# A change to a kernel

A Trainium2 kernel in Tile. Each change is traced through the code before it is run; then its result is given, and at the end why.

## The inputs

From the reference program:

~~~python
D_MODEL = 1024
BATCH = 1
SEQ = 1024
DEPTH = 2
N_EVEN = (DEPTH + 1) // 2
N_ODD = DEPTH // 2
HGRN_DIM = D_MODEL // 2
HGRN_HEAD_DIM = 128
HGRN_HEADS = HGRN_DIM // HGRN_HEAD_DIM
HGRN_CHUNK = 64
S5_DIM = D_MODEL - HGRN_DIM
S5_GROUP = 16
S5_GROUPS = S5_DIM // S5_GROUP
S5_STATE = 64
S5_DT_MIN = 1e-3
S5_DT_MAX = 1e-1
EVEN_IN = 4 * HGRN_DIM + S5_DIM
MLA_HEADS = 8
MLA_Q_RANK = 384
MLA_KV_RANK = 256
MLA_NOPE = 128
MLA_ROPE = 64
MLA_V = 128
MLA_QK = MLA_NOPE + MLA_ROPE
ODD_IN = MLA_Q_RANK + MLA_KV_RANK + MLA_ROPE
ROPE_THETA = 10000.0
Q_BLOCK = 128
D_FF = 2816
CONV_W = 3
EPS = 1e-6
kernel_name = "hybrid_hgrn2_s5_mla_convffn"
~~~

The reference program's inputs, by name, type and shape:

~~~text
x: float32 [1, 1024, 1024]
positions: int32 [1, 1024]
norm_mix_g: float32 [2, 1024]
norm_ffn_g: float32 [2, 1024]
final_norm_g: float32 [1024]
even_w_in: float32 [1, 1024, 2560]
hgrn_lb_logits: float32 [2, 512]
hgrn_norm_g: float32 [1, 512]
s5_a_re: float32 [1, 32, 64]
s5_a_im: float32 [1, 32, 64]
s5_log_dt: float32 [1, 32]
s5_b_re: float32 [1, 32, 64, 16]
s5_b_im: float32 [1, 32, 64, 16]
s5_c_re: float32 [1, 32, 16, 64]
s5_c_im: float32 [1, 32, 16, 64]
s5_d: float32 [1, 512]
s5_w_glu: float32 [1, 512, 512]
s5_b_glu: float32 [1, 512]
even_w_out: float32 [1, 1024, 1024]
odd_w_in: float32 [1, 1024, 704]
mla_q_norm_g: float32 [1, 384]
mla_w_uq: float32 [1, 384, 1536]
mla_kv_norm_g: float32 [1, 256]
mla_w_ukv: float32 [1, 256, 2048]
odd_w_out: float32 [1, 1024, 1024]
ffn_w_in: float32 [2, 1024, 5632]
ffn_conv_w: float32 [2, 3, 2816]
ffn_conv_b: float32 [2, 2816]
ffn_w_out: float32 [2, 2816, 1024]
~~~

## The kernel

This version passes the check below. Parts that the changes do not touch are left out, as marked.

~~~python
import math
from contextlib import ExitStack, contextmanager
import numpy as np
import concourse.bacc as bacc
import concourse.bass as bass
import concourse.tile as tile
from concourse import mybir
from concourse.bass_utils import run_bass_kernel_spmd
from concourse.masks import make_identity
F32 = mybir.dt.float32
F32R = mybir.dt.float32r
BF16 = mybir.dt.bfloat16
# ... lines 13 to 16 left out
P = 128
D = 1024
S = 1024
HALF = 512
KD = D // P
TB = HALF // P
FF = 2816
NF = FF // P
EPS = 1e-6
HG = 512
HEADS = 4
S5C = 8
NCH = S // S5C
GROUPS, STATE, GH = 32, 64, 16
GB = 4
# ... lines 32 to 37 stand in the diff
ROUND = 12582912.0
class Trunk:
    def __init__(self, ctx, tc, a, out):
        self.ctx, self.tc, self.nc, self.a, self.out = ctx, tc, tc.nc, a, out
        pool = lambda **k: ctx.enter_context(tc.tile_pool(reuse_waits="tile", **k))
        self.const = pool(name="const", bufs=1)
        self.big = pool(name="big", bufs=7)
        self.small = pool(name="small", bufs=2)
        self.constants()
    @contextmanager
    def weights(self, bufs):
        with self.tc.tile_pool(name="w", bufs=2, reuse_waits="tile") as self.w:
            self.wb = bufs
            yield
    @contextmanager
    def psum(self, **banks):
        with self.tc.tile_pool(name="ps", bufs=1, space=bass.MemoryType.PSUM, reuse_waits="tile") as self.ps:
            self.banks = banks
            yield
    def slot(self, tag, shape, dtype=F32, name="slot"):
        bufs = {"h": 2, "hn": 2, "g": 3}[tag]
        return self.big.tile(shape, dtype, tag=tag, name=name, bufs=bufs)
    def bank(self, name="bank", tag="mm"):
        return self.ps.tile([P, HALF], F32, tag=tag, name=name, bufs=self.banks[tag])
    def constants(self):
        nc, c = self.nc, self.const
        self.ident = c.tile([P, P], F32, name="ident")
        make_identity(nc, self.ident)
        self.ident16 = c.tile([P, P], BF16, name="ident16")
        nc.vector.tensor_copy(self.ident16, self.ident)
        mask = c.tile([P, P], F32, name="mask")
        nc.gpsimd.memset(mask, 0.0)
# ... lines 70 to 74 left out
    def split(self, hi, lo, src, scale=None):
        nc = self.nc
        if scale is None:
            nc.scalar.activation(hi, src, AF.Copy)
            nc.vector.tensor_tensor(out=lo, in0=src, in1=hi.bitcast(F32), op=ALU.subtract)
        else:
            if isinstance(scale, float):
                nc.scalar.activation(hi, src, AF.Copy, scale=scale)
            else:
                nc.scalar.activation(hi, src, AF.Identity, scale=scale)
            nc.vector.scalar_tensor_tensor(
                out=lo, in0=src, scalar=scale, in1=hi.bitcast(F32), op0=ALU.mult, op1=ALU.subtract
            )
    def weight(self, src):
        nc = self.nc
        if len(src.shape) == 4:
            _, k, h, c = src.shape
            n = h * c
            view = lambda t: t[:, : k * n].rearrange("p (k h c) -> p k h c", k=k, h=h)
        else:
            _, k, n = src.shape
            view = lambda t: t[:, : k * n].rearrange("p (k n) -> p k n", k=k)
        raw = self.w.tile([P, 1024], F32, tag="raw", name="raw", bufs=2 if self.wb < 5 else 3)
        hi = self.w.tile([P, 1024], F32R, tag="whi", name="whi", bufs=self.wb)
        lo = self.w.tile([P, 1024], F32R, tag="wlo", name="wlo", bufs=self.wb)
        if len(src.shape) == 4:
            for i in range(k):
                nc.sync.dma_start(out=view(raw)[:, i], in_=src[:, i])
        else:
            nc.sync.dma_start(out=view(raw), in_=src)
        self.split(hi[:, : k * n], lo[:, : k * n], raw[:, : k * n])
        v = lambda t: t[:, : k * n].rearrange("p (k n) -> p k n", k=k)
        return v(hi), v(lo)
    def mm3(self, out, l, r, start, stop):
        mm = self.nc.tensor.matmul
        mm(out, l[0], r[0], start=start, stop=False)
        mm(out, l[0], r[1], start=False, stop=False)
        mm(out, l[1], r[0], start=False, stop=stop)
    def rstd(self, ss, n, width, tag="v"):
        nc, sm = self.nc, self.small
        v = sm.tile([P, 16], F32, tag=tag, name="v")[:, :width]
        i = sm.tile([P, 16], I32, tag=tag + "i", name="vi")[:, :width]
        y = sm.tile([P, 16], F32, tag=tag + "y", name="vy")[:, :width]
        t = sm.tile([P, 16], F32, tag=tag + "t", name="vt")[:, :width]
        nc.vector.tensor_scalar(out=v, in0=ss, scalar1=1.0 / n, scalar2=EPS, op0=ALU.mult, op1=ALU.add)
        nc.vector.tensor_scalar(
            out=i, in0=v.bitcast(I32), scalar1=1, scalar2=None, op0=ALU.logical_shift_right
        )
        nc.vector.tensor_scalar(
            out=y.bitcast(I32), in0=i, scalar1=-1, scalar2=0x5F375A86, op0=ALU.mult, op1=ALU.add
        )
        for _ in range(3):
            nc.vector.tensor_tensor(out=t, in0=y, in1=y, op=ALU.mult)
            nc.vector.scalar_tensor_tensor(out=t, in0=t, scalar=-0.5, in1=v, op0=ALU.mult, op1=ALU.mult)
            nc.vector.scalar_tensor_tensor(out=y, in0=t, scalar=1.5, in1=y, op0=ALU.add, op1=ALU.mult)
        return y
    def gain(self, row):
        t = self.w.tile([P, D], F32, tag="gain", name="gain", bufs=1)
        self.nc.sync.dma_start(out=t, in_=row.to_broadcast([P, D]))
        return t
    def norm_rows(self, h, g, batch=4, tags=("hn", "hn")):
        nc = self.nc
        hi = self.slot(tags[0], [P, KD, HALF], F32R, name="hn_hi")
        lo = self.slot(tags[1], [P, KD, HALF], F32R, name="hn_lo")
        ss = self.small.tile([P, TB], F32, tag="ss", name="ss")
        for b0 in range(0, TB, batch):
            xs = []
            for t in range(b0, b0 + batch):
                junk = self.small.tile([P, D], F32, tag="xn", name="junk")
                nc.scalar.activation(junk, h[:, t], AF.Square, accum_out=ss[:, t:t + 1])
            r = self.rstd(ss[:, b0:b0 + batch], D, batch)
            for t in range(b0, b0 + batch):
                xn = self.small.tile([P, D], F32, tag="xn", name="xn")
# ... lines 148 to 150 left out
                for q in range(2):
                    ps = self.bank(name="tps", tag="t")
# ... lines 153 to 156 left out
                    dst = lambda x: x[:, 4 * q:4 * q + 4, t * P:(t + 1) * P]
# ... lines 158 to 160 left out
        V = self.nc.vector
# ... lines 162 to 165 left out
        V.tensor_scalar(out=r, in0=x, scalar1=-88.0, scalar2=88.7, op0=ALU.max, op1=ALU.min)
        V.tensor_scalar(out=k, in0=r, scalar1=1.0 / math.log(2.0), scalar2=ROUND, op0=ALU.mult, op1=ALU.add)
        V.tensor_scalar(out=k, in0=k, scalar1=ROUND, scalar2=None, op0=ALU.subtract)
# ... lines 169 to 171 left out
        V.tensor_scalar(out=dst, in0=r, scalar1=1.0 / 5040.0, scalar2=None, op0=ALU.mult)
        for c in (1 / 720.0, 1 / 120.0, 1 / 24.0, 1 / 6.0, 0.5, 1.0):
            V.scalar_tensor_tensor(out=dst, in0=dst, scalar=c, in1=r, op0=ALU.add, op1=ALU.mult)
        V.tensor_scalar(out=k, in0=k, scalar1=127.0, scalar2=8388608.0, op0=ALU.add, op1=ALU.mult)
        V.tensor_copy(i, k)
        V.scalar_tensor_tensor(out=dst, in0=dst, scalar=1.0, in1=i.bitcast(F32), op0=ALU.add, op1=ALU.mult)
    def cmul(self, outr, outi, ar, ai, br, bi, t):
        V = self.nc.vector
        V.tensor_tensor(out=outr, in0=ar, in1=br, op=ALU.mult)
        V.tensor_tensor(out=t, in0=ai, in1=bi, op=ALU.mult)
        V.tensor_tensor(out=outr, in0=outr, in1=t, op=ALU.subtract)
        V.tensor_tensor(out=outi, in0=ar, in1=bi, op=ALU.mult)
        V.tensor_tensor(out=t, in0=ai, in1=br, op=ALU.mult)
        V.tensor_tensor(out=outi, in0=outi, in1=t, op=ALU.add)
    def turn_rows(self, src, rows, cols, name):
        ps = self.bank(name=name, tag="t")
        self.nc.tensor.transpose(ps[:cols, :rows], src, self.ident[:rows, :rows])
        return ps[:cols, :rows]
    def s5_setup(self, sp, setup_pool):
        nc, a = self.nc, self.a
        V = nc.vector
        G, H = GROUPS, GH
        st = {}
# ... lines 195 to 203 left out
        st.update(turn=turn, quarter=quarter)
        with setup_pool() as tp:
            tmp = lambda shape, name: tp.tile(shape, F32, name=name, bufs=1)
            cols = {}
            for name in ("a_re", "a_im"):
                rows = tmp([G, P], name + "_rows")
# ... lines 210 to 216 left out
            dt, mag, ang, n, sin, cos, t = (tmp([P, G], x) for x in ("dt", "mag", "ang5", "n5", "sin5", "cos5", "t5"))
# ... lines 218 to 238 left out
            for k in (1, 2, 4):
                lo, hi = slice(1, k + 1), slice(k + 1, 2 * k + 1)
# ... lines 241 to 266 left out
            wide = [P, G, H]
# ... lines 268 to 276 left out
            for dst, order, sc in ((z1, ("c_re", "c_im"), neg), (z2, ("c_im", "c_re"), -1.0)):
                rows = tp.tile([P, 4, P], F32, tag="crows", name="crows", bufs=1)
# ... lines 279 to 300 left out
    def s5_block(self, sp, st, b, u_dram, z_dram, zT):
        nc = self.nc
        V = nc.vector
        gs = slice(GB * b, GB * (b + 1))
        L = S5C
# ... lines 306 to 308 left out
        m, half = b // 2, b % 2
# ... lines 310 to 328 left out
        ps = self.bank(name="abps", tag="s5")
# ... lines 330 to 350 left out
        V.tensor_tensor(out=ks[:, :, :GH], in0=ks[:, :, :GH], in1=dd, op=ALU.add)
# ... lines 352 to 362 left out
        V.tensor_scalar(out=n, in0=f, scalar1=ROUND, scalar2=ROUND, op0=ALU.add, op1=ALU.subtract)
        V.tensor_tensor(out=f, in0=f, in1=n, op=ALU.subtract)
        sinE = t_(shape3, "sinE")
        nc.scalar.activation(sinE, f, AF.Sin, scale=st["turn"])
# ... lines 367 to 369 left out
        lps = self.bank(name="lsps", tag="s5")
# ... lines 371 to 380 left out
        V.tensor_tensor(out=loc, in0=loc, in1=cosE, op=ALU.mult)
        V.tensor_tensor(out=locs, in0=locs, in1=sinE, op=ALU.mult)
        V.tensor_tensor(out=loc, in0=loc, in1=locs, op=ALU.add)
# ... lines 384 to 390 left out
        V.tensor_tensor(out=w, in0=w, in1=cosE, op=ALU.mult)
        V.tensor_tensor(out=ws, in0=ws, in1=sinE, op=ALU.mult)
        s = t_(shape3, "s")
        V.memset(s[:, :, 0], 0.0)
        V.tensor_tensor(out=s[:, :, 1:], in0=w[:, :, :NCH - 1], in1=ws[:, :, :NCH - 1], op=ALU.subtract)
# ... lines 396 to 402 left out
        V.tensor_scalar(out=q, in0=q, scalar1=0.044715, scalar2=1.0, op0=ALU.mult, op1=ALU.add)
        V.tensor_tensor(out=q, in0=q, in1=y, op=ALU.mult)
        nc.scalar.activation(q, q, AF.Tanh, scale=math.sqrt(2 / math.pi))
        V.scalar_tensor_tensor(out=z, in0=q, scalar=1.0, in1=y, op0=ALU.add, op1=ALU.mult)
# ... lines 407 to 415 left out
        V = nc.vector
        t_ = lambda name: hp.tile([P, HALF], F32, tag="hm", name=name, bufs=6)
        f = t_("f")
        nc.scalar.activation(f, fps, AF.Tanh, scale=0.5)
# ... lines 420 to 422 left out
        V.tensor_scalar(out=kd, in0=f, scalar1=-1.0, scalar2=1.0, op0=ALU.mult, op1=ALU.add)
        V.tensor_copy(d1[:, ::64], f[:, ::64])
        V.memset(f[:, ::64], 0.0)
        V.tensor_tensor_scan(out=e1, data0=f, data1=d1, initial=0.0, op0=ALU.mult, op1=ALU.add)
# ... lines 427 to 429 left out
        V.tensor_tensor(out=kd, in0=kd, in1=inv, op=ALU.mult)
    def hgrn_head(self, hp, hd, kd, qd, el, v, state, first):
        nc = self.nc
        V = nc.vector
# ... lines 434 to 440 left out
        V.tensor_tensor(out=fk[:, 0::2], in0=el[:, 0::2], in1=el[:, 1::2], op=ALU.mult)
# ... lines 442 to 444 left out
        wide = [P, 8, 64]
        V.tensor_tensor(out=c8(qp), in0=c8(qd), in1=fq.unsqueeze(2).to_broadcast(wide), op=ALU.mult)
        V.tensor_tensor(out=c8(k2), in0=c8(kd), in1=fk.unsqueeze(2).to_broadcast(wide), op=ALU.mult)
        aps, tps = self.bank(name="attps", tag="t"), self.bank(name="k2ps", tag="t")
        mm = nc.tensor.matmul
# ... lines 450 to 455 left out
        att, kn = t_("att"), t_("kn2")
# ... lines 457 to 465 left out
        st = t_("st")
        ops = self.bank(name="ohps", tag="t")
# ... lines 468 to 483 left out
        V = nc.vector
        ss = hp.tile([P, TB * HEADS], F32, tag="hss", name="hss")
# ... lines 486 to 491 left out
        V.tensor_tensor(out=v, in0=v, in1=g, op=ALU.mult)
        vv = v.rearrange("p n (h d) -> p (n h) d", d=P)
        V.tensor_tensor(out=vv, in0=vv, in1=r.unsqueeze(2).to_broadcast([P, TB * HEADS, P]), op=ALU.mult)
        for hd in range(HEADS):
# ... lines 496 to 515 left out
        acc = [self.bank(name="tt") for _ in range(TB)]
        for k0 in range(0, KD, 2):
# ... lines 518 to 527 left out
    def even(self, x, hp, s5_pool, y_pool):
        nc, tc, a = self.nc, self.tc, self.a
        V = nc.vector
        w = a["even_w_in"][0]
        g_row = self.gain(a["norm_mix_g"][0:1])
        with tc.high_priority():
            hn = [self.norm_rows(x[0], g_row, batch=1)]
# ... lines 535 to 538 left out
        for m0 in range(0, 4, 2):
            for half in range(2):
                cs = slice(half * 64, half * 64 + 64)
# ... lines 542 to 552 left out
        V.tensor_tensor(out=mx[:, 0], in0=lg[:, 0], in1=lg[:, 1], op=ALU.max)
        V.tensor_tensor(out=lg, in0=lg, in1=mx.to_broadcast([P, 2, HEADS]), op=ALU.subtract)
        self.exp(e, lg, hp, "le")
        V.tensor_tensor(out=lbA, in0=e[:, 0], in1=e[:, 1], op=ALU.add)
        V.reciprocal(lbA, lbA)
        V.tensor_tensor(out=lbB, in0=e[:, 0], in1=lbA, op=ALU.mult)
        V.tensor_scalar(out=lbA, in0=lbB, scalar1=-0.5, scalar2=0.5, op0=ALU.mult, op1=ALU.add)
        V.tensor_tensor(out=lbB, in0=lbB, in1=lbA, op=ALU.add)
# ... lines 561 to 564 left out
        with s5_pool("s5") as tables:
            st = self.s5_setup(tables, lambda: s5_pool("s5_setup"))
            with s5_pool("s5_work") as sp:
# ... lines 568 to 574 left out
                def project(half, step):
# ... lines 576 to 583 left out
                    for h0 in range(0, HEADS, 2):
                        def gates(m, ps):
                            hd = h0 + m
                            el[half, hd] = hp.tile([P, 8], F32, tag="el", name="el", bufs=8)
# ... lines 588 to 613 left out
        with y_pool() as yp:
# ... lines 615 to 622 left out
            for half in range(2):
                hb = self.load_rows(half)
                tiles = [(y[half][:, 0, k], y[half][:, 1, k]) for y in (yb, ya) for k in range(4)]
                rows = a["even_w_out"][0]
# ... lines 627 to 629 left out
    def glu(self, yp, zT):
# ... lines 631 to 634 left out
        for half in range(2):
# ... lines 636 to 642 left out
            for m0 in range(0, 4, 2):
                wt = self.weight(a["s5_w_glu"][0][:, m0 * P:(m0 + 2) * P].rearrange("(k p) n -> p k n", p=P))
# ... lines 645 to 656 left out
    def ffn(self, L, h, pool, after=None):
        nc, tc = self.nc, self.tc
        w_in, w_out = self.a["ffn_w_in"][L], self.a["ffn_w_out"][L]
        taps = self.columns(pool, [self.a["ffn_conv_w"][L][i] for i in range(3)] + [self.a["ffn_conv_b"][L]], NF)
        g_row = self.gain(self.a["norm_ffn_g"][L:L + 1])
        carry = pool.tile([P, NF, 2], F32, name="carry", bufs=1)
        for half in range(2):
            with tc.high_priority():
                hn = self.norm_rows(h[half], g_row)
            for f0, f1 in ((0, 12), (12, NF)):
                g = []
                for f in range(f0, f1, 2):
# ... lines 669 to 671 left out
                    for base in (0, FF):
                        c0 = base + f * P
                        pair = [self.bank(name="au") for _ in range(2)]
                        for kc in range(2):
                            wt = self.weight(
# ... lines 677 to 690 left out
                    for m in range(2):
# ... lines 692 to 695 left out
                        g.append((gt[:, i, 0], gt[:, i, 1]))
                last = after is not None and f1 == NF
                self.project_rows(h[half], g, w_out[f0 * P:f1 * P], after=after if last else None, half=half)
    def conv_gate(self, pool, a, taps, carry, f, half):
# ... lines 700 to 705 left out
        nc.scalar.activation(ax[:, 2:], a, AF.Copy)
# ... lines 707 to 709 left out
        col = lambda i: taps[:, i, f:f + 1]
        nc.vector.tensor_scalar(out=t, in0=ax[:, 2:], scalar1=col(2), scalar2=col(3), op0=ALU.mult, op1=ALU.add)
        for s in (1, 0):
            nc.vector.scalar_tensor_tensor(
                out=t, in0=ax[:, s:s + HALF], scalar=col(s), in1=t, op0=ALU.mult, op1=ALU.add
# ... lines 715 to 726 stand in the diff
                r0 = k0 if not isinstance(w, list) else k0 % 4
                wt = self.weight(rows[r0 * P:(r0 + n) * P, cols].rearrange("(k p) n -> p k n", p=P))
                for t in range(TB):
                    for k in range(n):
                        kk = k0 + k
                        self.mm3(
                            acc[t],
                            [v[:, t * P:(t + 1) * P] for v in x[kk]],
                            [v[:, k] for v in wt],
                            kk == 0, kk == nk - 1,
                        )
            for t in range(TB):
                nc.vector.tensor_tensor(out=h[:, t, cols], in0=h[:, t, cols], in1=acc[t], op=ALU.add)
                if after is not None and col == 1:
                    after(h, half, t)
    def columns(self, pool, rows, n, name="cols"):
        nc = self.nc
        r = len(rows) * n
        assert r <= P
        t = self.small.tile([P, P], F32, tag="rows", name="rows")
        for i, row in enumerate(rows):
            nc.sync.dma_start(out=t[i * n:(i + 1) * n], in_=row.rearrange("(n p) -> n p", p=P))
        ps = self.bank(name="colps", tag="t")
        nc.tensor.transpose(ps[:, :r], t[:r], self.ident[:r, :r])
        c = pool.tile([P, len(rows), n], F32, name=name, bufs=1)
        nc.vector.tensor_copy(c, ps[:, :r].rearrange("p (i n) -> p i n", n=n))
        return c
    def rope_tables(self, pool):
# ... lines 755 to 763 left out
        ps = self.bank(name="posps")
# ... lines 765 to 767 left out
        wide = [P, nb, nf]
        ang, n = (pool.tile(wide, F32, name=x, bufs=1) for x in ("ang", "turns"))
        sin, cos = (pool.tile(wide, F32, name=x, bufs=1) for x in ("sin", "cos"))
        nc.vector.tensor_tensor(
            out=ang, in0=fr.unsqueeze(1).to_broadcast(wide), in1=pos.unsqueeze(2).to_broadcast(wide), op=ALU.mult
        )
        self.reduce(ang, n)
        self.trig(sin, cos, ang, n)
        return cos, sin
    def reduce(self, ang, n):
        V = self.nc.vector
        V.tensor_scalar(out=n, in0=ang, scalar1=1.0 / (2 * math.pi), scalar2=ROUND, op0=ALU.mult, op1=ALU.add)
        V.tensor_scalar(out=n, in0=n, scalar1=ROUND, scalar2=None, op0=ALU.subtract)
        for c in (TWO_PI_HI, TWO_PI_MID, TWO_PI_LO):
            V.scalar_tensor_tensor(out=ang, in0=n, scalar=-c, in1=ang, op0=ALU.mult, op1=ALU.add)
        lim = 3.1415925
        V.tensor_scalar(out=ang, in0=ang, scalar1=lim, scalar2=-lim, op0=ALU.min, op1=ALU.max)
    def trig(self, sin, cos, ang, n):
        nc = self.nc
        V = nc.vector
        nc.scalar.activation(sin, ang, AF.Sin)
        V.scalar_tensor_tensor(out=n, in0=ang, scalar=-1.0, in1=ang, op0=ALU.mult, op1=ALU.max)
        V.tensor_scalar(out=ang, in0=n, scalar1=-1.0, scalar2=math.pi / 2, op0=ALU.mult, op1=ALU.add)
        nc.scalar.activation(cos, ang, AF.Sin)
    def rotate(self, pool, dst, src, cos, sin):
        V = self.nc.vector
        n = dst.shape[1]
        x, y = src[:, :, : ROPE // 2], src[:, :, ROPE // 2:]
        t = pool.tile([P, 8, ROPE // 2], F32, tag="rot", name="rot")[:, :n]
        for o, u, v, op in ((dst[:, :, : ROPE // 2], cos, sin, ALU.subtract), (dst[:, :, ROPE // 2:], sin, cos, ALU.add)):
            V.tensor_tensor(out=o, in0=x, in1=u, op=ALU.mult)
            V.tensor_tensor(out=t, in0=y, in1=v, op=ALU.mult)
            V.tensor_tensor(out=o, in0=o, in1=t, op=op)
    def mla(self, h, keep, pool):
        nc, tc, a = self.nc, self.tc, self.a
# ... lines 803 to 816 stand in the diff
                    tags = ("hn", "hn") if half == 0 else ("h", "g")
                    hn.append(self.norm_rows(h[half], g_row, tags=tags))
                    nc.sync.dma_start(out=spill[half], in_=h[half])
# ... lines 820 to 882 stand in the diff
                    ps.rearrange("p (h c) -> p h c", h=MH),
# ... lines 884 to 895 stand in the diff
                        for k in range(2):
                            tt = t0 + t
                            self.mm3(
                                ps[:, t * 256:(t + 1) * 256],
                                [ck[:, i, k, tt * P:(tt + 1) * P] for i in range(2)],
# ... lines 901 to 941 stand in the diff
            ps = self.bank(name="knps")
            for k in range(2):
# ... lines 944 to 966 stand in the diff
                n = min(HALF, -(-kmax // 256) * 256 - c * HALF)
# ... lines 968 to 978 stand in the diff
                sc.append((ps, min(kmax, (c + 1) * HALF) - c * HALF))
            mx = sm.tile([P, 3], F32, tag="mx", name="mx", bufs=4)
            sv = sm.tile([P, 4], F32, tag="sv", name="sv", bufs=4)
            for c, (ps, n) in enumerate(sc):
# ... lines 983 to 989 left out
            for c, (ps, n) in enumerate(sc):
                nc.scalar.activation(
                    p[:, c * HALF:c * HALF + n], ps[:, :n], AF.Exp, bias=nm, accum_out=sv[:, c:c + 1]
                )
            tot = sv[:, 0:1]
            if nch == 2:
                tot = sv[:, 2:3]
                nc.vector.tensor_tensor(out=tot, in0=sv[:, 0:1], in1=sv[:, 1:2], op=ALU.add)
            nc.vector.reciprocal(out=sv[:, 3:4], in_=tot)
            nc.vector.tensor_scalar(
# ... lines 1000 to 1012 stand in the diff
                    if q is None:
                        off = P
                        nc.gpsimd.memset(hi[:, :P].bitcast(F32), 0.0)
                        nc.gpsimd.memset(lo[:, :P].bitcast(F32), 0.0)
                        continue
                    w = 256 * u + P * v
                    nc.tensor.transpose(ps[:, w:w + P], pb[q][:, kk * P:(kk + 1) * P], self.ident)
            self.split(hi[:, off:], lo[:, off:], ps[:, off:])
            for u, (kk, _) in enumerate(order[j:j + 2]):
                self.mm3(
                    ops[:, :256],
                    [vt[:, x, kk, e * VD:(e + 1) * VD] for x in range(2)],
                    [x[:, 256 * u:256 * u + 256] for x in (hi, lo)],
# ... lines 1026 to 1031 stand in the diff
    def final(self, g_row, pool):
        nc = self.nc
        def after(h, half, t):
            ss = pool.tile([P, 1], F32, tag="fss", name="fss")
            o = pool.tile([P, D], F32, tag="fo", name="o")
            nc.scalar.activation(o, h[:, t], AF.Square, accum_out=ss)
            r = self.rstd(ss, D, 1, "f")
            nc.vector.scalar_tensor_tensor(
                out=o, in0=h[:, t], scalar=r, in1=g_row, op0=ALU.mult, op1=ALU.mult
            )
            t0 = half * HALF + t * P
            nc.sync.dma_start(out=self.out[t0:t0 + P], in_=o)
        return after
    def load_rows(self, half):
        h = self.slot("h", [P, TB, D], name="h")
        for t in range(TB):
            t0 = half * HALF + t * P
            self.nc.sync.dma_start(out=h[:, t], in_=self.a["x"][0, t0:t0 + P])
        return h
def trunk(tc, a, out, parts=("mix0", "ffn0", "mix1", "ffn1")):
    with ExitStack() as ctx:
        T = Trunk(ctx, tc, a, out)
        pool = lambda n: tc.tile_pool(name=n, bufs=2, reuse_waits="tile")
        h = [T.load_rows(i) for i in range(2)]
        for part in parts:
            if part == "mix0":
# ... lines 1058 to 1064 stand in the diff
                with T.weights(5), T.psum(mm=6, t=2), pool(part) as fp:
                    last = None
                    if part == parts[-1]:
                        fin = fp.tile([P, D], F32, name="final_g", bufs=1)
                        tc.nc.sync.dma_start(
                            out=fin, in_=a["final_norm_g"].rearrange("(o d) -> o d", o=1).to_broadcast([P, D])
                        )
                        last = T.final(fin, fp)
                    T.ffn(L, h, fp, after=last)
INS = [
    "x", "positions", "norm_mix_g", "norm_ffn_g", "final_norm_g", "even_w_in", "hgrn_lb_logits",
    "hgrn_norm_g", "s5_a_re", "s5_a_im", "s5_log_dt", "s5_b_re", "s5_b_im", "s5_c_re", "s5_c_im",
    "s5_d", "s5_w_glu", "s5_b_glu", "even_w_out", "odd_w_in", "mla_q_norm_g", "mla_w_uq",
    "mla_kv_norm_g", "mla_w_ukv", "odd_w_out", "ffn_w_in", "ffn_conv_w", "ffn_conv_b", "ffn_w_out",
]
def build(shapes, **kw):
    nc = bacc.Bacc("TRN2", target_bir_lowering=False, num_devices=1, dynamic_dma_scratch_size=1024)
    a = {
        n: nc.dram_tensor(f"in_{n}", list(shapes[n]), I32 if n == "positions" else F32, kind="ExternalInput").ap()
        for n in INS
    }
    out = nc.dram_tensor("trunk_out", [S, D], F32, kind="ExternalOutput").ap()
# ... lines 1087 to 1094 left out
~~~

## The check

Each version is built for the chip and then run in the instruction-level simulator with its race detector on. The run must end, and the outputs must be finite and agree with the reference within bounds. A version can fail by a data race, a semaphore race, a deadlock, NaN or inf, wrong values, a read of memory that it has not written, or a refusal by the build. The simulator fills memory that was never written with NaN and refuses most reads of bytes that still belong to an earlier tile. Tile gives a tile its slot at its first write; tiles of one tag take their slots in the order in which the code first writes them, while other ready work may be reordered; a deadlock over slots is found when the kernel is built. The race detector takes semaphore waits and drains, with what follows from them, as order. Queue order serves between TensorE's matmuls and transposes, except in the row-tile case below; on another engine it does not order a compute instruction's write after an earlier compute instruction's read, whatever the distance. It also counts as data races, when nothing orders them, two engines on one PSUM bank and 32-partition quadrant, reads included; two matmuls from different row tiles of one tiling mode into one bank and quadrant; and two Pool instructions in which different Q7 cores both read or both write the same 16 partitions, the cores being counted from each operand's start partition. A wait on an engine's compute instruction covers its earlier compute instructions. Most reads of SBUF or PSUM bytes last written under another tensor's name are refused, padding included.

## Change 1, to the kernel above

~~~diff
--- before.py
+++ after.py
@@ -32,6 +32,9 @@
 QR, KVR, ROPE, NOPE, VD, MH = 384, 256, 64, 128, 128, 8
 QK = NOPE + ROPE
 ORDER = (0, 1, 2, 3)
+AHEAD = 2
+ROPE_LAG = 2
+IN_BUFS = 8
 TWO_PI_HI = 6.28125
 TWO_PI_MID = float(np.float32(2 * math.pi - TWO_PI_HI))
 TWO_PI_LO = float(np.float32(2 * math.pi - TWO_PI_HI - TWO_PI_MID))
@@ -715,12 +718,12 @@
             )
         nc.scalar.activation(t, t, AF.Silu)
         return t
-    def project_rows(self, h, x, w, after=None, half=0):
+    def project_rows(self, h, x, w, after=None, half=0, tags=("mm",) * TB):
         nc = self.nc
         nk = len(x)
         for col in range(2):
             cols = slice(col * HALF, (col + 1) * HALF)
-            acc = [self.bank(name="row") for _ in range(TB)]
+            acc = [self.bank(name="row", tag=tag) for tag in tags]
             for k0 in range(0, nk, 2):
                 n = min(2, nk - k0)
                 rows = w if not isinstance(w, list) else w[k0 // 4]
@@ -803,14 +806,16 @@
         NT = S // P
         w_in = a["odd_w_in"][0]
         w_uq, w_ukv = a["mla_w_uq"][0], a["mla_w_ukv"][0]
-        g_row = self.gain(a["norm_mix_g"][1:2])
         spill = [tc.dram_tile([P, TB, D], F32, name=f"h_spill{i}") for i in range(2)]
-        with self.psum(mm=6, t=2), pool("mla_in") as tp:
-            qg = self.columns(tp, [a["mla_q_norm_g"][0]], QR // P, "qg")
-            kg = self.columns(tp, [a["mla_kv_norm_g"][0]], KVR // P, "kg")
+        ka = keep.tile([P, S], F32R, name="ka", bufs=1)
+        kb = keep.tile([P, S], F32R, name="kb", bufs=1)
+        with self.weights(IN_BUFS), self.psum(mm=6, t=2), pool("mla_in") as tp:
+            g_row = self.gain(a["norm_mix_g"][1:2])
+            gains = {}
+            for name, n in (("q", QR), ("kv", KVR)):
+                gains[name] = tp.tile([P, n], F32, name=name + "_gain", bufs=1)
+                nc.sync.dma_start(out=gains[name], in_=a[f"mla_{name}_norm_g"].to_broadcast([P, n]))
             cos, sin = self.rope_tables(tp)
-            ka = keep.tile([P, S], F32R, name="ka", bufs=1)
-            kb = keep.tile([P, S], F32R, name="kb", bufs=1)
             hn = []
             for half in range(2):
                 with tc.high_priority():
@@ -820,63 +825,24 @@
             cq = [self.slot("g", [P, QR // P, S], F32R, name=n) for n in ("cq_hi", "cq_lo")]
             ck = self.slot("h", [P, 2, KVR // P, S], F32R, name="ckv")
             qr = self.slot("h", [P, NT, MH * ROPE], F32, name="qr")
-            for half in range(2):
-                span = slice(half * HALF, (half + 1) * HALF)
-                for c0, n, r, gain in ((0, QR, QR, qg), (QR, KVR + ROPE, KVR, kg)):
-                    acc = [self.bank(name="low") for _ in range(TB)]
-                    for k0 in range(0, KD, 2):
-                        wt = self.weight(w_in[k0 * P:(k0 + 2) * P, c0:c0 + n].rearrange("(k p) n -> p k n", p=P))
-                        for t in range(TB):
-                            for k in range(2):
-                                self.mm3(
-                                    acc[t][:, :n],
-                                    [x[:, k0 + k, t * P:(t + 1) * P] for x in hn[half]],
-                                    [x[:, k] for x in wt],
-                                    k0 + k == 0, k0 + k == KD - 1,
-                                )
-                    ss = tp.tile([P, TB], F32, tag="lss", name="lss")
-                    low = tp.tile([P, TB, QR], F32, tag="low", name="low", bufs=1)
-                    for t in range(TB):
-                        nc.scalar.activation(low[:, t, :r], acc[t][:, :r], AF.Square, accum_out=ss[:, t:t + 1])
-                    rs = self.rstd(ss, r, TB, "l")
-                    if n > r:
-                        kr = tp.tile([P, TB, ROPE], F32, tag="kr", name="kr")
-                    for t in range(TB):
-                        nc.vector.tensor_scalar(
-                            out=low[:, t, :r], in0=acc[t][:, :r], scalar1=rs[:, t:t + 1], scalar2=None, op0=ALU.mult
-                        )
-                        if n > r:
-                            nc.scalar.activation(kr[:, t], acc[t][:, r:n], AF.Copy)
-                    for k in range(r // P):
-                        ps = self.bank(name="lps", tag="t")
-                        for t in range(TB):
-                            nc.tensor.transpose(ps[:, t * P:(t + 1) * P], low[:, t, k * P:(k + 1) * P], self.ident)
-                        if r == QR:
-                            dst = [x[:, k, span] for x in cq]
-                        else:
-                            dst = [ck[:, i, k, span] for i in range(2)]
-                        self.split(dst[0], dst[1], ps, scale=gain[:, 0, k:k + 1])
-                    if n > r:
-                        rr = tp.tile([P, TB, 2 * ROPE], F32, tag="rr", name="rr")
-                        self.rotate(tp, rr[:, :, :ROPE], kr, cos[:, half * TB:(half + 1) * TB], sin[:, half * TB:(half + 1) * TB])
-                        ps = self.bank(name="krps", tag="t")
-                        nc.gpsimd.tensor_copy(rr[:, :, ROPE:], rr[:, :, :ROPE])
-                        for t in range(TB):
-                            nc.tensor.transpose(ps[:, t * P:(t + 1) * P], rr[:, t], self.ident)
-                        for lo, x in ((slice(0, ROPE), ka), (slice(ROPE, P), kb)):
-                            y = kb if x is ka else ka
-                            nc.scalar.activation(y[lo, span], ps[lo], AF.Copy)
-                            nc.vector.tensor_tensor(
-                                out=x[lo, span], in0=ps[lo], in1=y[lo, span].bitcast(F32), op=ALU.subtract
-                            )
+            parts = (("q", 0, QR, QR, cq), ("kv", QR, KVR + ROPE, KVR, [ck[:, 0], ck[:, 1]]))
+            wts = {
+                name: [
+                    self.weight(w_in[k0 * P:(k0 + 2) * P, c0:c0 + n].rearrange("(k p) n -> p k n", p=P))
+                    for k0 in range(0, KD, 2)
+                ]
+                for name, c0, n, _, _ in parts
+            }
             wr = w_uq.rearrange("(k p) (h c) -> p k h c", p=P, c=QK)[:, :, :, NOPE:]
-            wa, wb = self.weight(wr[:, 0:2]), self.weight(wr[:, 2:3])
-            for t in range(NT):
+            wide = [P, MH, ROPE // 2]
+            rope = []
+            def q_rope(t):
+                if not rope:
+                    wa, wb = self.weight(wr[:, 0:2]), self.weight(wr[:, 2:3])
+                    rope.extend([x[:, k] for x in wk] for wk, k in ((wa, 0), (wa, 1), (wb, 0)))
                 ps = self.bank(name="qrps")
                 for k in range(3):
-                    wk = [x[:, k] for x in wa] if k < 2 else [x[:, 0] for x in wb]
-                    self.mm3(ps, [x[:, k, t * P:(t + 1) * P] for x in cq], wk, k == 0, k == 2)
-                wide = [P, MH, ROPE // 2]
+                    self.mm3(ps, [x[:, k, t * P:(t + 1) * P] for x in cq], rope[k], k == 0, k == 2)
                 self.rotate(
                     tp,
                     qr[:, t].rearrange("p (h c) -> p h c", h=MH),
@@ -884,12 +850,65 @@
                     cos[:, t].unsqueeze(1).to_broadcast(wide),
                     sin[:, t].unsqueeze(1).to_broadcast(wide),
                 )
-        with self.psum(mm=2, sc=3, t=2, o=1), pool("attn") as at:
+            for t in range(NT):
+                half, tb = t // TB, t % TB
+                cols = slice(t * P, (t + 1) * P)
+                if tb == 0:
+                    kr = tp.tile([P, TB, ROPE], F32, tag="kr", name="kr")
+                ss = tp.tile([P, 2], F32, tag="lss", name="lss")
+                acc = []
+                for j, (name, c0, n, r, dst) in enumerate(parts):
+                    ps = self.bank(name="low")
+                    for k in range(KD):
+                        self.mm3(
+                            ps[:, :n],
+                            [x[:, k, tb * P:(tb + 1) * P] for x in hn[half]],
+                            [x[:, k % 2] for x in wts[name][k // 2]],
+                            k == 0, k == KD - 1,
+                        )
+                    low = tp.tile([P, QR], F32, tag="low", name="low", bufs=4)
+                    nc.scalar.activation(low[:, :r], ps[:, :r], AF.Square, scale=r ** -0.5, accum_out=ss[:, j:j + 1])
+                    acc.append((ps, low))
+                nc.scalar.activation(kr[:, tb], acc[1][0][:, KVR:KVR + ROPE], AF.Copy)
+                rs = self.rstd(ss, 1, 2, "l")
+                for j, (name, c0, n, r, dst) in enumerate(parts):
+                    ps, low = acc[j]
+                    nc.vector.scalar_tensor_tensor(
+                        out=low[:, :r], in0=ps[:, :r], scalar=rs[:, j:j + 1], in1=gains[name], op0=ALU.mult, op1=ALU.mult
+                    )
+                    ps = self.bank(name="lps", tag="t")
+                    for k in range(r // P):
+                        nc.tensor.transpose(ps[:, k * P:(k + 1) * P], low[:, k * P:(k + 1) * P], self.ident)
+                    self.split(dst[0][:, :, cols], dst[1][:, :, cols], ps[:, :r].rearrange("p (k n) -> p k n", n=P))
+                if tb == TB - 1:
+                    span = slice(half * HALF, (half + 1) * HALF)
+                    rr = tp.tile([P, TB, 2 * ROPE], F32, tag="rr", name="rr")
+                    self.rotate(tp, rr[:, :, :ROPE], kr, cos[:, half * TB:(half + 1) * TB], sin[:, half * TB:(half + 1) * TB])
+                    ps = self.bank(name="krps", tag="t")
+                    nc.gpsimd.tensor_copy(rr[:, :, ROPE:], rr[:, :, :ROPE])
+                    for u in range(TB):
+                        nc.tensor.transpose(ps[:, u * P:(u + 1) * P], rr[:, u], self.ident)
+                    for lo, x in ((slice(0, ROPE), ka), (slice(ROPE, P), kb)):
+                        y = kb if x is ka else ka
+                        nc.scalar.activation(y[lo, span], ps[lo], AF.Copy)
+                        nc.vector.tensor_tensor(
+                            out=x[lo, span], in0=ps[lo], in1=y[lo, span].bitcast(F32), op=ALU.subtract
+                        )
+                if t >= ROPE_LAG:
+                    q_rope(t - ROPE_LAG)
+            for t in range(NT - ROPE_LAG, NT):
+                q_rope(t)
+        with self.weights(3), self.psum(mm=2, sc=3, t=2, o=1), pool("attn") as at:
             o = [tc.dram_tile([P, MH, HALF], F32, name=f"o_spill{i}") for i in range(2)]
-            for hp in range(MH // 2):
-                wkv = self.weight(w_ukv[:, hp * 512:(hp + 1) * 512].rearrange("(k p) n -> p k n", p=P))
-                vt = self.slot("g", [P, 2, NT, 2 * VD], F32R, name="vt")
-                wv = [x.rearrange("p k (e n) -> p k e n", e=2)[:, :, :, NOPE:] for x in wkv]
+            wkv, heads, vt, scored, last = {}, {}, {}, [], {}
+            def prepare(hd):
+                hp, e = hd // 2, hd % 2
+                if e == 0:
+                    wkv[hp] = self.weight(w_ukv[:, hp * 512:(hp + 1) * 512].rearrange("(k p) n -> p k n", p=P))
+                heads[hd] = self.head(at, hd, e, wkv[hp], w_uq, cq, ck, qr)
+            def values(hp):
+                vt[hp] = self.slot("g", [P, 2, NT, 2 * VD], F32R, name="vt")
+                wv = [x.rearrange("p k (e n) -> p k e n", e=2)[:, :, :, NOPE:] for x in wkv[hp]]
                 for t0 in range(0, NT, 2):
                     ps = self.bank(name="vps")
                     for t in range(2):
@@ -901,41 +920,48 @@
                                 [x[:, k] for x in wv],
                                 k == 0, k == 1,
                             )
-                    self.split(vt[:, 0, t0:t0 + 2], vt[:, 1, t0:t0 + 2], ps.rearrange("p (t n) -> p t n", t=2))
-                qb = [self.slot("hn", [P, 3, S], F32R, name="qb") for _ in range(2)]
-                for half in range(2):
-                    span = slice(half * HALF, (half + 1) * HALF)
-                    ps = self.bank(name="qsps", tag="t")
-                    for t in range(TB):
-                        nc.tensor.transpose(
-                            ps[:, t * P:(t + 1) * P], qr[:, half * TB + t, hp * P:(hp + 1) * P], self.ident
-                        )
-                    for e in range(2):
-                        hi, lo = slice(e * ROPE, (e + 1) * ROPE), slice((1 - e) * ROPE, (2 - e) * ROPE)
-                        st = qb[e][:, 2, span]
-                        self.split(st[hi], st[lo], ps[hi], scale=QK ** -0.5)
-                for e in range(2):
-                    self.head(at, 2 * hp + e, e, wkv, w_uq, cq, ck, qb[e], (ka, kb)[e], (kb, ka)[e], vt, o)
+                    self.split(vt[hp][:, 0, t0:t0 + 2], vt[hp][:, 1, t0:t0 + 2], ps.rearrange("p (t n) -> p t n", t=2))
+            def weigh():
+                hd, i, pb = scored.pop(0)
+                if hd // 2 not in vt:
+                    values(hd // 2)
+                self.mix(at, hd, hd % 2, i, pb, vt[hd // 2], o[i // 2], last.get(i // 2) if hd == MH - 1 else None)
+            for hd in range(MH):
+                prepare(hd)
+                for i in ORDER:
+                    scored.append((hd, i, self.scores(at, hd % 2, i, heads[hd], (ka, kb)[hd % 2], (kb, ka)[hd % 2])))
+                    if len(scored) > AHEAD:
+                        weigh()
+                    if hd == MH - 1 and i == ORDER[0]:
+                        last[0] = self.gather(o[0], MH - 1)
+            while scored:
+                weigh()
             h2 = []
-        with self.psum(mm=6, t=2):
             for half in range(2):
                 hb = self.slot("h", [P, TB, D], name="h")
                 nc.sync.dma_start(out=hb, in_=spill[half])
                 h2.append(hb)
-                hi = self.slot("g", [P, MH, HALF], F32R, name="o_hi")
-                lo = self.slot("g", [P, MH, HALF], F32R, name="o_lo")
-                ob = self.slot("hn", [P, MH, HALF], F32, name="o_rows")
-                nc.sync.dma_start(out=ob, in_=o[half])
-                for k in range(MH):
-                    self.split(hi[:, k], lo[:, k], ob[:, k])
-                self.project_rows(hb, [(hi[:, k], lo[:, k]) for k in range(MH)], a["odd_w_out"][0])
+                hi, lo = last[0] if half == 0 else self.gather(o[1], MH)
+                self.project_rows(
+                    hb, [(hi[:, k], lo[:, k]) for k in range(MH)], a["odd_w_out"][0], tags=("mm", "mm", "sc", "sc")
+                )
         return h2
-    def head(self, at, hd, e, wkv, w_uq, cq, ck, qb, ka, kb, vt, o):
+    def gather(self, o, n):
+        hi = self.slot("g", [P, MH, HALF], F32R, name="o_hi")
+        lo = self.slot("g", [P, MH, HALF], F32R, name="o_lo")
+        rows = self.slot("hn", [P, MH, HALF], F32, name="o_rows")
+        self.nc.sync.dma_start(out=rows[:, :n], in_=o[:, :n])
+        for k in range(n):
+            self.split(hi[:, k], lo[:, k], rows[:, k])
+        return hi, lo
+    def head(self, at, hd, e, wkv, w_uq, cq, ck, qr):
         nc = self.nc
         scale = QK ** -0.5
         wq = self.weight(w_uq[:, hd * QK:hd * QK + NOPE].rearrange("(k p) n -> p k n", p=P))
-        NT = S // P
-        kn, qn, qs = [], [], []
+        qb = self.slot("hn", [P, 3, S], F32R, name="qb")
+        kn = []
+        pair = slice((hd - e) * ROPE, (hd - e + 2) * ROPE)
+        hi, lo = slice(e * ROPE, (e + 1) * ROPE), slice((1 - e) * ROPE, (2 - e) * ROPE)
         for half in range(2):
             span = slice(half * HALF, (half + 1) * HALF)
             kt = at.tile([P, 2, HALF], F32R, tag="kn", name="kn", bufs=4)
@@ -944,23 +970,26 @@
                 self.mm3(ps, [x[:, k, e * 256:e * 256 + NOPE] for x in wkv], [ck[:, i, k, span] for i in range(2)], k == 0, k == 1)
             self.split(kt[:, 0], kt[:, 1], ps)
             kn.append(kt)
-            qt = qb[:, 0:2, span]
             ps = self.bank(name="qnps")
             for k in range(3):
                 self.mm3(ps, [x[:, k] for x in wq], [x[:, k, span] for x in cq], k == 0, k == 2)
-            self.split(qt[:, 0], qt[:, 1], ps, scale=scale)
-            qn.append(qt)
-            qs.append(qb[:, 2, span])
-        for i in ORDER:
-            self.attend(at, hd, e, i, qn[i // 2], qs[i // 2], kn, ka, kb, vt, o[i // 2])
-    def attend(self, at, hd, e, i, qt, st, kn, ka, kb, vt, o):
+            self.split(qb[:, 0, span], qb[:, 1, span], ps, scale=scale)
+            ps = self.bank(name="qsps", tag="t")
+            for t in range(TB):
+                nc.tensor.transpose(ps[:, t * P:(t + 1) * P], qr[:, half * TB + t, pair], self.ident)
+            st = qb[:, 2, span]
+            self.split(st[hi], st[lo], ps[hi], scale=scale)
+        return kn, qb
+    def scores(self, at, e, i, head, ka, kb):
         nc = self.nc
         sm = self.small
+        kn, qb = head
+        hr = slice(e * ROPE, (e + 1) * ROPE)
         pb = []
         for b in (2 * i, 2 * i + 1):
-            rows = slice((b % TB) * P, (b % TB + 1) * P)
+            rows = slice(b * P, (b + 1) * P)
             kmax = (b + 1) * P
-            p = at.tile([P, S], F32, tag="p", name="p", bufs=4)
+            p = at.tile([P, S], F32, tag="p", name="p", bufs=6)
             nch = -(-kmax // HALF)
             sc = []
             for c in range(nch):
@@ -968,11 +997,10 @@
                 cols = slice(c * HALF, c * HALF + n)
                 ps = self.bank(name="score", tag="sc")
                 mm = nc.tensor.matmul
-                self.mm3(ps[:, :n], [qt[:, j, rows] for j in range(2)], [kn[c][:, j, :n] for j in range(2)], True, False)
+                self.mm3(ps[:, :n], [qb[:, j, rows] for j in range(2)], [kn[c][:, j, :n] for j in range(2)], True, False)
                 diag = kmax > c * HALF and kmax <= (c + 1) * HALF
-                mm(ps[:, :n], st[:, rows], ka[:, cols], start=False, stop=False)
-                hr = slice(e * ROPE, (e + 1) * ROPE)
-                mm(ps[:, :n], st[hr, rows], kb[hr, cols], start=False, stop=not diag)
+                mm(ps[:, :n], qb[:, 2, rows], ka[:, cols], start=False, stop=False)
+                mm(ps[:, :n], qb[hr, 2, rows], kb[hr, cols], start=False, stop=not diag)
                 if diag:
                     d0 = b * P - c * HALF
                     mm(ps[:, d0:d0 + P], self.ident16, self.mask16, start=False, stop=True)
@@ -1000,13 +1028,16 @@
                 out=p[:, :kmax], in0=p[:, :kmax], scalar1=sv[:, 3:4], scalar2=None, op0=ALU.mult
             )
             pb.append(p)
+        return pb
+    def mix(self, at, hd, e, i, pb, vt, o, direct=None):
+        nc = self.nc
         ops = self.bank(name="ops", tag="o")
         kA, kB = 2 * i, 2 * i + 1
         order = [(kB, (None, 1)), (kA, (0, 1))] + [(kk, (0, 1)) for kk in range(kA)]
         for j in range(0, len(order), 2):
             ps = self.bank(name="ptps", tag="t")
-            hi = at.tile([P, HALF], F32R, tag="pth", name="pth", bufs=4)
-            lo = at.tile([P, HALF], F32R, tag="ptl", name="ptl", bufs=4)
+            hi = at.tile([P, HALF], F32R, tag="pth", name="pth", bufs=3)
+            lo = at.tile([P, HALF], F32R, tag="ptl", name="ptl", bufs=3)
             off = 0
             for u, (kk, src) in enumerate(order[j:j + 2]):
                 for v, q in enumerate(src):
@@ -1026,6 +1057,9 @@
                     j + u == 0, j + u == len(order) - 1,
                 )
         c0 = (kA % TB) * P
+        if direct is not None:
+            self.split(direct[0][:, hd, c0:c0 + 256], direct[1][:, hd, c0:c0 + 256], ops[:, :256])
+            return
         ot = at.tile([P, 256], F32, tag="ot", name="ot")
         nc.scalar.activation(ot, ops[:, :256], AF.Copy)
         nc.sync.dma_start(out=o[:, hd, c0:c0 + 256], in_=ot)
@@ -1058,7 +1092,7 @@
                 with T.weights(3), T.psum(mm=4, t=2, s5=2), pool("hgrn") as hp:
                     h = T.even(h, hp, pool, lambda: pool("mix_out"))
             elif part == "mix1":
-                with T.weights(3), pool("mla") as keep:
+                with pool("mla") as keep:
                     h = T.mla(h, keep, pool)
             else:
                 L = int(part[3])
~~~

### Trace

1. The hunks, in order.
- Constants: `AHEAD = 2`, `ROPE_LAG = 2`, `IN_BUFS = 8`.
- `project_rows` takes one PSUM tag per `acc` bank.
- `mla` head: `ka`, `kb` move up; `self.weights(IN_BUFS)` opens a weight pool around `mla_in`; `gains` become `[P,384]` and `[P,256]` broadcast tiles in `tp`.
- Input projection: eight weight tiles `wts` are loaded up front; `q_rope(t)` uses tag `mm`, writes `qr`, and loads `wa`, `wb` on its first call.
- New loop over `t` in 0..7: two `mm` banks per trip, `low` with 4 bufs, one `rstd` over both columns, `q_rope(t-2)` at the end. Attention gets `weights(3)`, `prepare` and `values`.
- `weigh`, the head loop, `gather`; the output projection moves inside the attention pools with tags `mm, mm, sc, sc`.
- `head` now allocates `qb` (tag `hn`) and transposes `qr`; `scores` has `p` at 6 bufs.
- `mix`: `pth`, `ptl` at 3 bufs; a `direct` split for head 7.
- `trunk` drops `T.weights(3)` for `mix1`.

2. Does SBUF hold the pools that are open together during `mla_in`? The weight pool grows from 3 to 8 bufs, so the sum is formed, in bytes per partition.
- `big`: tag `h` is `[P, TB, D]` fp32 = 16384, 2 bufs; `hn` is `[P, KD, HALF]` = 16384, 2 bufs; `g` holds `hn_lo` and `vt` = 16384, 3 bufs. Total 7 × 16384 = 114688.
- `w`: `whi` 8 × 4096 = 32768; `wlo` 32768; `raw` has `bufs=2 if self.wb < 5 else 3`, so 3 × 4096 = 12288; `gain` 4096. Total 81920. The old pool was 12288 + 12288 + 8192 + 4096 = 36864, so this is 45056 more.
- `keep`: `ka`, `kb` = 8192.
- `small`: tag `xn` is `[P, D]` fp32 with 2 bufs = 8192; `rows` 2 × 512 = 1024; `rstd` tags `v`, `l`, `f` give 3 × 4 × 2 × 64 = 1536.
- `const`: `ident` 512, `ident16` 256, `mask` 512; the lines for `mask16` are left out.
- Running total: 114688 + 81920 + 8192 + 10752 + 1280 = 216832.

3. The pool `tp` on top of that.
- `gains`: 1536 + 1024 = 2560.
- `low`: 4 × 1536 = 6144.
- `kr`: 2 × (4 × 64 × 4) = 2048. `rr`: 2 × (4 × 128 × 4) = 4096. `rot`: 2 × (8 × 32 × 4) = 2048.
- `ang`, `turns`, `sin`, `cos`: `nb` and `nf` are left out, but `cos[:, t]` is indexed for t up to 7 and broadcast to width `ROPE // 2`, so each is 8 × 32 × 4 = 1024, total 4096.
- Sum 20992, without `lss` and the unseen rope tiles.
Grand total 216832 + 20992 = 237824. The Trainium skill, page "SBUF — State Buffer", gives 224 KiB active per partition, which is 229376 bytes; `build` also reserves `dynamic_dma_scratch_size=1024`, leaving 228352. The excess is 9472 bytes. With `const`, `rows` and the `rstd` tags ignored, the sum is 233984, still past the physical size. Cross-check against the passing version: 237824 − 45056 − about 2500 for the smaller old gains is near 190000, which fits. The pools `big`, `small`, `const`, `keep`, `w` and `tp` are nested `with` blocks, all open at once. The new `mla_in` phase does not fit.

4. Do `wa` and `wb` get a slot? `wts` makes 4 + 4 = 8 tiles of `whi`, equal to `IN_BUFS`. Each is read on every trip by `wts[name][k // 2]`, last at t = 7. `q_rope(0)` runs at the end of t = 2 and asks for `whi` tiles nine and ten. They get a slot only after the t = 7 matmuls of part `q`. Bank `qrps` of `q_rope(0)` is first written by a matmul reading `rope[0]`, and the `mm` tiles named `low` of t = 3 are written after it in code. Tiles of one tag are first written in code order, so t = 3 waits for `qrps`, `qrps` waits for `wa`, and `wa` waits for t = 7. That is a cycle.

5. Does `qr` get a slot? Tag `h` has 2 slots. After the two spills they hold `hn[1]` hi (`tags = ("h", "g")`) and `ck`. `rotate` begins with `V.tensor_tensor(out=o, in0=x, in1=u)` into `qr`, which needs `hn[1]` hi released, after the `kv` matmuls of t = 7. Each `qrps` bank is held until then: one after t = 2, four after t = 5, five after t = 6. At t = 7 one of six `mm` banks is free, and two are needed together, because `rs = self.rstd(ss, 1, 2, "l")` needs both columns of `ss` before either bank is read for the last time. A second cycle, independent of step 4.

6. Arithmetic of the new norm. `Square` with `scale=r ** -0.5` accumulates the sum of x²/r, and `rstd(ss, 1, ...)` adds `EPS`: the mean square, as before. The gain now multiplies along the free dimension before the transpose, with `gains[name]` of width `r` against `ps[:, :r]`; one PSUM input only, so the operand is legal. `kr[:, tb]` is filled for tb 0..3 before `rotate` reads it at `tb == TB - 1`. The values agree with the old form.

7. Attention indices. `rows = slice(b * P, ...)` now indexes the full-length `qb`, b up to 7, within S. `pair` for hd = 5, e = 1 is 256..384, equal to the old `hp * P` with hp = 2. With `AHEAD = 2`, three entries of two `p` tiles are live: 6 bufs match. `kn` needs 2 per head of 4 bufs.

8. The early gather. At hd = 7, i = 0, after `weigh`, `scored` holds (6,3) and (7,0); (6,0) and (6,1) have been mixed, so `o[0][:, :7]` is complete before `gather(o[0], 7)` reads it. Column 7 comes from `direct` for i = 0, 1; `last.get(1)` is None, so i = 2, 3 go to `o[1]`.

9. Tag `g` there. `cq` holds two slots until `prepare(7)`; `vt[3]` holds the third; `o_hi` and `o_lo` take the freed `cq` slots. The second gather needs two more: one from `vt[3]`, one after the first `project_rows`. At earlier pairs `vt[hp]` waits only for the last mix of the pair before, which precedes it in code. No cycle arises here. Tags `mm, mm, sc, sc` fit banks `mm=2, sc=3`.

10. Weighing. Two faults are certain, both at build time: the SBUF excess of step 3 and the slot cycles of steps 4 and 5. Slots can be handed out only from pools that have addresses, so the shortage of about 9 KiB should be met before the scheduler reaches trip t = 3 of the loop; the Trainium skill does not say in which order the builder reports them. The forecast is a refusal for lack of SBUF space, with a deadlock over slots as the second candidate.

Verdict before the run: the build refuses it (chance of passing: 2 in 100).

### Result

The version was refused by the build.

~~~text
ValueError: Not enough space for pool "mla_in" with 21.71875 kb per partition, max_allocated=0 in MemoryType.SB. There was 10.03125 kb per partition left
  Pool allocated at kernel.py:812
  line 1126, in kernel: nc = build({n: v.shape for n, v in arrays.items()})
  line 1122, in build: trunk(tc, a, out, **kw)
  line 1086, in trunk: with ExitStack() as ctx:
~~~

## Trying a fix

Steps 2 and 3 found it: 10.03125 kb is left for `mla_in`, which asks 21.71875, 11968 bytes too few. `wts` fills at most 768 of 1024 columns, so narrower tiles, with rope weights loaded one `k` each, supply the space. Steps 4 and 5 name the hidden cycles; `ROPE_LAG = 8` removes both.

~~~diff
--- before.py
+++ after.py
@@ -34,5 +34,5 @@
 ORDER = (0, 1, 2, 3)
 AHEAD = 2
-ROPE_LAG = 2
+ROPE_LAG = 8
 IN_BUFS = 8
 TWO_PI_HI = 6.28125
@@ -49,7 +49,7 @@
         self.constants()
     @contextmanager
-    def weights(self, bufs):
+    def weights(self, bufs, width=1024):
         with self.tc.tile_pool(name="w", bufs=2, reuse_waits="tile") as self.w:
-            self.wb = bufs
+            self.wb, self.ww = bufs, width
             yield
     @contextmanager
@@ -98,7 +98,7 @@
             _, k, n = src.shape
             view = lambda t: t[:, : k * n].rearrange("p (k n) -> p k n", k=k)
-        raw = self.w.tile([P, 1024], F32, tag="raw", name="raw", bufs=2 if self.wb < 5 else 3)
-        hi = self.w.tile([P, 1024], F32R, tag="whi", name="whi", bufs=self.wb)
-        lo = self.w.tile([P, 1024], F32R, tag="wlo", name="wlo", bufs=self.wb)
+        raw = self.w.tile([P, self.ww], F32, tag="raw", name="raw", bufs=2 if self.wb < 5 else 3)
+        hi = self.w.tile([P, self.ww], F32R, tag="whi", name="whi", bufs=self.wb)
+        lo = self.w.tile([P, self.ww], F32R, tag="wlo", name="wlo", bufs=self.wb)
         if len(src.shape) == 4:
             for i in range(k):
@@ -810,5 +810,5 @@
         ka = keep.tile([P, S], F32R, name="ka", bufs=1)
         kb = keep.tile([P, S], F32R, name="kb", bufs=1)
-        with self.weights(IN_BUFS), self.psum(mm=6, t=2), pool("mla_in") as tp:
+        with self.weights(IN_BUFS, 2 * QR), self.psum(mm=6, t=2), pool("mla_in") as tp:
             g_row = self.gain(a["norm_mix_g"][1:2])
             gains = {}
@@ -839,6 +839,6 @@
             def q_rope(t):
                 if not rope:
-                    wa, wb = self.weight(wr[:, 0:2]), self.weight(wr[:, 2:3])
-                    rope.extend([x[:, k] for x in wk] for wk, k in ((wa, 0), (wa, 1), (wb, 0)))
+                    for k in range(3):
+                        rope.append([x[:, 0] for x in self.weight(wr[:, k:k + 1])])
                 ps = self.bank(name="qrps")
                 for k in range(3):
~~~

Nineteen tiles shrink by 1024 bytes each, freeing 19456 against 11968 missing, so 7488 remain. With the rope projection after trip 7, its weights and `qr` wait only for reads that come earlier in the code. In attention the pool `attn` needs 55296 bytes; the smaller weight pool, without `gain`, leaves about 4 KiB. Left-out tiles there and the later slot order, not yet built, are the remaining risk. Chance of passing: 83 in 100.

The patched version passed the check.

The run confirms that the narrower tiles fit and that the patched version passes; it was not run on a chip. The patch cures the space fault. It gives up the overlap that a `ROPE_LAG` of 2 sought: every `q_rope` now follows the trip t = 7. Neither the slot cycles nor the `ROPE_LAG` hunk was tested alone, so the need for that hunk rests on the code.

## Why change 1 failed

A pool must fit in the SBUF that the pools open around it leave; the build compares the two when it places the pool. Before the change `mla_in` opened inside `T.weights(3)`, where the same `weight` lines came to 36864 bytes with `gain`, and that protected it.

On a chip. The build refuses this version, so no program exists and nothing reaches a chip.

The trace in hindsight. Step 3 decided it, on the pool sizes of step 2. Two figures are too low: step 3, "The excess is 9472 bytes", and step 10, "about 9 KiB". The message gives 22240 − 10272 = 11968 bytes. The partial sum 20992 for `tp` lacked 1248 bytes of the reported 22240, as step 3 allowed for. The other 1248 bytes of the gap lie in the space left: steps 2 and 3 give 228352 − 216832 = 11520 bytes where the message reports 10272, and the sum for `small` in step 2 omits the printed tags `ss`, `mx` and `sv`. The sizes of the rope tables and the `const` total rested on left-out lines, and the order of reporting in step 10 was a guess. The result settles that guess: the space refusal comes first. The cycles of steps 4 and 5 were never run, since the patched version removes them together with the shortage.

To carry over. When a change raises `bufs`, adds or widens tiles, or opens a pool inside others, add up in bytes every pool open at that point, including buffer counts that switch on a threshold such as `self.wb < 5`. Compare the declared tile width with the widest weight actually loaded in that phase.
